# A change to a kernel

A Trainium2 kernel in Tile for eight cores. Each change is traced through the code before it is run; then its result is given, and at the end why.

## The inputs

From the reference program:

~~~python
D_MODEL = 1024
BATCH = 1
SEQ = 512
DEPTH = 1
GRID_W = 64
MIX_WIDTH = D_MODEL
NA_HEADS = 8
NA_WIDTH = MIX_WIDTH // 2
NA_HEAD_DIM = NA_WIDTH // NA_HEADS
NA_WIN_ROWS = 8
NA_WIN_COLS = 16
HG_HEADS = 4
HG_WIDTH = MIX_WIDTH // 4
HG_VAL_DIM = HG_WIDTH // HG_HEADS
HG_KEY_DIM = 64
HG_KWIDTH = HG_HEADS * HG_KEY_DIM
HG_CHUNK = 64
MEM_TOKENS = 256
MEM_HEADS = 4
MEM_WIDTH = MIX_WIDTH // 4
MEM_HEAD_DIM = MEM_WIDTH // MEM_HEADS
IN_SPLITS = (NA_WIDTH, NA_WIDTH, NA_WIDTH,
             HG_KWIDTH, HG_KWIDTH, HG_KWIDTH,
             HG_WIDTH, HG_WIDTH,
             MEM_WIDTH)
IN_WIDTH = sum(IN_SPLITS)
PEER_HEADS = 8
PEER_NKEYS = 128
PEER_TOPK = 16
PEER_QDIM = 256
N_EXPERTS = PEER_NKEYS * PEER_NKEYS
PEER_BLOCK = 128
RMS_EPS = 1e-6
kernel_name = 'hybrid_natten_hgrn2_memxattn_peer_encoder'
_drawn_inputs = setup_float32
def setup_float32(seed: int = 0) -> dict:
    key = jax.random.key(0)
    ks = jax.random.split(key, 16)
    nrm = lambda k, shape, scale: jax.random.normal(k, shape, jnp.float32) * scale
    return {
        'x': nrm(ks[0], (BATCH, SEQ, D_MODEL), 1.0),
        'mem': nrm(ks[1], (BATCH, MEM_TOKENS, D_MODEL), 1.0),
        'attn_norm_g': 1.0 + nrm(ks[2], (DEPTH, D_MODEL), 0.02),
        'w_in': nrm(ks[3], (DEPTH, D_MODEL, IN_WIDTH), D_MODEL ** -0.5),
        'na_rpb': nrm(ks[4], (DEPTH, NA_HEADS, 2 * NA_WIN_ROWS - 1, 2 * NA_WIN_COLS - 1), 0.1),
        'hg_lower_bound': nrm(ks[5], (2, DEPTH + 1, HG_KWIDTH), 0.1),
        'hg_out_norm_g': 1.0 + nrm(ks[6], (DEPTH, HG_WIDTH), 0.02),
        'mem_norm_g': 1.0 + nrm(ks[7], (DEPTH, D_MODEL), 0.02),
        'w_mem_kv': nrm(ks[8], (DEPTH, D_MODEL, 2 * MEM_WIDTH), D_MODEL ** -0.5),
        'w_out': nrm(ks[9], (DEPTH, MIX_WIDTH, D_MODEL), MIX_WIDTH ** -0.5),
        'ffn_norm_g': 1.0 + nrm(ks[10], (DEPTH, D_MODEL), 0.02),
        'peer_w_query': nrm(ks[11], (DEPTH, D_MODEL, PEER_HEADS * PEER_QDIM), D_MODEL ** -0.5),
        'peer_sub_keys': nrm(ks[12], (DEPTH, PEER_HEADS, 2, PEER_NKEYS, PEER_QDIM // 2), (PEER_QDIM // 2) ** -0.5),
        'peer_u': nrm(ks[13], (DEPTH, N_EXPERTS, D_MODEL), D_MODEL ** -0.5),
        'peer_v': nrm(ks[14], (DEPTH, N_EXPERTS, D_MODEL), 0.5),
        'final_norm_g': 1.0 + nrm(ks[15], (D_MODEL,), 0.02),
    }
def setup_float32(seed=0):
    import zlib
    import numpy as np
    out = dict(_drawn_inputs(seed))
    spreads = {}
    factors = {'hg_out_norm_g': 13.135,
     'mem_norm_g': 5.814,
     'final_norm_g': 8.187,
     'na_rpb': 6.743,
     'ffn_norm_g': 3.519}
    for name, (base, spread) in spreads.items():
        noise = np.random.default_rng([zlib.crc32(name.encode()), seed]).standard_normal(out[name].shape)
        drawn = base * np.exp(spread * noise) if base else spread * noise
        out[name] = __import__('jax').numpy.asarray(drawn.astype(out[name].dtype))
    for name, factor in factors.items():
        out[name] = (out[name] * factor).astype(out[name].dtype)
    return out
def setup_inputs():
    return {k: jnp.asarray(v).astype(jnp.bfloat16) for k, v in setup_float32(0).items()}
~~~

## The kernel

This version passes the check below. Parts that the changes do not touch are left out, as marked.

~~~python
import ml_dtypes
import numpy as np
import concourse.bass as bass
from concourse import mybir
BF = mybir.dt.bfloat16
F32 = mybir.dt.float32
I32 = mybir.dt.int32
U32 = mybir.dt.uint32
U16 = mybir.dt.uint16
ALU = mybir.AluOpType
ACT = mybir.ActivationFunctionType
AX = mybir.AxisListType
GROUPS = [list(range(8))]
EPS = 1e-6
def input_shard_spec():
    return {
        "peer_u": (None, ("core_a", "core_b", "hbm"), None),
        "peer_v": (None, ("core_a", "core_b", "hbm"), None),
    }
def _bf(a):
    return np.asarray(a, dtype=np.float32).astype(ml_dtypes.bfloat16)
C_FLIP, C_NAM, C_CAUS, C_IOTA, C_SEL, C_KEY, C_CODE, C_END = 0, 128, 192, 448, 576, 640, 896, 996
CAND_ROWS = [(0, 1, 16), (1, 1, 8), (2, 1, 5), (3, 1, 4), (4, 1, 3), (5, 3, 2), (8, 8, 1)]
NCAND = 50
POOL_NEG = -3.0e38
def _cand_codes():
    code = []
    for a0, na, nb in CAND_ROWS:
        for a in range(a0, a0 + na):
            for b in range(nb):
                code.append(a * 16 + b)
    return np.array(code, dtype=np.int32)
def _table():
    eye = np.eye(128, dtype=np.float32)
# ... lines 35 to 37 left out
    namask = np.tile(np.where(inwin, 0.0, -30000.0)[::-1], (2, 1))
# ... lines 39 to 41 left out
    iota = np.tile(np.arange(128), (128, 1))
    key = np.tile(np.arange(128, dtype=np.int32), (128, 1))
    code = np.tile(_cand_codes(), (128, 1))
# ... lines 45 to 47 left out
        parts = [_bf(flip), _bf(namask), words(causal), _bf(iota),
                 _bf(eye[:, (c % 2) * 64:(c % 2) * 64 + 64]), words(key), words(code)]
        table[c] = np.concatenate(parts, axis=1)
    return table
FRONT = "khSkqhhqbhhqhhhqqShhkQhqhshvghhhhhgkhkq0hhhktvt1r0Hvhtr022hhrz1g120h03zhyz1120z2h13yzm0v2ozbT12tzmmMz3z2mMm3302mmm1m3133mM03xoommxxxxxxxx"
BACK = "wwwwed0123tyyyeuuUUuuUUeeeeuuUeuUeuUeeUueeUueeUueuUUuuUUuUrurUrrrdrurudUdUrrrurudrUUdudurduuduudrduuduududurrudruduududugududurudruuddrrrdgddgdgddggggdgggdgggdggggdggdgggdgggdggggdggdggggdgggdggdgggd0g0g0dg1gd1g12d22dd01d2tdtYt3t333yttYttytytYtffftffyttYttytytYttytfftfYtftffytfytfYtftfytfftfYtftytytYttfytfftfYtftffytfytfYttfytfftfYtftyyfffffffff"
def _emit(done, chains, order, alt):
    need = {c: "" for c in chains}
    queue = list(order)
    free = lambda c: c not in chains or all(t in done for t in need[c].split())
    while set(chains) - {"w"}:
        s = next((s for s in queue if free(s.lower())), None) or next(c for c in chains if free(c))
        if s in queue:
            queue.remove(s)
        c = s.lower()
        if c in chains:
            alt[0] = s != c
            try:
                need[c] = next(chains[c]) or ""
            except StopIteration:
                del chains[c]
def kernel(tc, ins, outs):
    nc = tc.nc
    out = outs[0]
    V, S, P, T = nc.vector, nc.scalar, nc.gpsimd, nc.tensor
    SP = nc.sync
# ... lines 74 to 80 left out
    rpb_d = nc.dram_tensor("rpb_pad", [1, 640], BF)
# ... lines 82 to 84 left out
    def sync_after(inst, earlier, why):
        tc.add_manual_dep(inst.ins, earlier.ins.name,
                          mybir.DependencyInfo(mybir.DependencyClass.Sync, mybir.DependencyReason.DATA), reason=why)
    A2A = "R P S F -> S P R F"
    AG = "R P F -> S P R F"
    with tc.sbuf_pool(name="const", bufs=1) as cp, \
# ... lines 91 to 93 left out
        def bank(shape, dt=F32):
            return pp.tile(shape, dt, name="bk", tag="bk")
        epsc = cp.tile([128, 1], F32, name="epsc")
        ones = cp.tile([128, 128], BF, name="ones")
        startm = cp.tile([128, 8, 32], F32, name="startm")
        gr = cp.tile([28, 128], BF, name="gr")
        ga = cp.tile([8, 128], BF, name="ga")
        glb = cp.tile([2, 128], BF, name="glb")
        spare = pw_pool.tile([128, 512], F32, name="spare")
        def rstd_of(r, ss, n, rows=slice(0, 128)):
            S.activation(out=r, in_=ss, func=ACT.Ln, scale=1.0 / n, bias=epsc[rows, :])
            S.activation(out=r, in_=r, func=ACT.Exp, scale=-0.5)
        tab = cp.tile([128, C_END], BF, name="tab")
        eyet = cp.tile([128, 128], BF, name="eyet")
        eye = eyet[:]
        permt = cp.tile([128, 2, 128], BF, name="permt")
# ... lines 110 to 116 left out
        code = tab[:, C_CODE:C_CODE + 2 * NCAND].bitcast(I32)
        us = bp.tile([128, 16, 1024], BF, name="us")
        uT = bp.tile([128, 8, 2048], BF, name="uT")
        vs = bp.tile([128, 16, 1024], BF, name="vs")
        wo = bp.tile([128, 8, 1024], BF, name="wo")
        wq = bp.tile([128, 8, 256], BF, name="wq")
        sk = bp.tile([128, 2, 128], BF, name="sk")
        xo = bp.tile([64, 1024], BF, name="xo")
        send_na = bp.tile([64, 8, 64], BF, name="send_na")
        send_me = bp.tile([128, 8, 32], BF, name="send_me")
        send_hg = bp.tile([128, 8, 96], BF, name="send_hg")
        gcol = cp.tile([128, 28], F32, name="gcol")
        gme, gff, gfin, hgn = gcol[:, 0:8], gcol[:, 8:16], gcol[:, 16:24], gcol[:, 24:28]
        lbr = cp.tile([128, 2], F32, name="lbr")
        gat = cp.tile([128, 8, 2], BF, name="gat")
        R = slice(64, 128)
# ... lines 133 to 140 left out
        class Exchange:
            def __init__(self, recv, n):
                self.block = tc.collective(replica_groups=GROUPS, shared_outs=list(recv), sems=n)
                self.cc = self.block.__enter__()
                self.n = 0
            def send(self, dst, src, acquire, gather=False):
                sem = self.cc.sems[self.n]
                inc = self.cc.remote_dma_broadcast_einops(dst, src, remote_sem=sem, **({"repeat": AG} if gather else {"rearrange": A2A}))
                self.n += 1
                return lambda: self.cc.wait_inc(sem, inc, acquire=list(acquire))
            def close(self):
                self.block.__exit__(None, None, None)
        def comm(pairs, recv, gather=False):
            ex = Exchange(recv, len(pairs))
            waits = [ex.send(dst, src, recv, gather) for dst, src in pairs]
            for w in waits:
                w()
            ex.close()
        with tc.manual_schedule(), \
             tc.sbuf_pool(name="work", bufs=1) as wp, tc.sbuf_pool(name="rot", bufs=4) as rp:
            hT = wp.tile([128, 8, 512], BF, name="hT")
            eb = wp.tile([128, 512], F32, name="eb")
            xs = wp.tile([128, 4, 1024], BF, name="xs")
            wz = wp.tile([128, 8, 512], BF, name="wz")
            ms = wp.tile([128, 2, 1024], BF, name="ms")
            wk = wp.tile([128, 8, 128], BF, name="wk")
            bt = wp.tile([128, 14, 64], BF, name="bt")
            kn = wp.tile([128, 4, 4, 64], BF, name="kn")
            atm = wp.tile([128, 4, 128], BF, name="atm")
            bm = wp.tile([128, 14, 64], BF, name="bm")
            onesf = wp.tile([128, 128], F32, name="onesf")
            def rows8(dst, nm):
                src = ins[nm] if nm == "final_norm_g" else ins[nm][0]
                P.dma_start(out=dst, in_=src[:].rearrange("(k p) -> k p", p=128) if nm == "final_norm_g" else src.rearrange("(k p) -> k p", p=128))
# ... lines 175 to 187 left out
            def warm(n):
                for _ in range(n):
                    T.matmul(spare[:, 0:128], lhsT=ones[:], rhs=ones[:], start=True, stop=True)
            def wcols(col, st):
                return SP.dma_start(out=wz[:, :, col:col + 64], in_=w_in[:, bass.ds(st, 64)].rearrange("(k p) c -> p k c", p=128))
# ... lines 193 to 221 left out
            big = []
            def throttled(dst, src, depth=3):
                d_ = SP.dma_start(out=dst, in_=src)
                if len(big) >= depth:
                    sync_after(d_, big[-depth], "few loads in flight beside the exchanges")
                big.append(d_)
# ... lines 228 to 238 left out
            junk = cp.tile([128, 1024], BF, name="junk")
            zN = wp.tile([128, 4, 256], BF, name="zN")
            rx = wp.tile([128, 4], F32, name="rx")
            rT = wp.tile([128, 512], F32, name="rT")
            diag = eb[:].rearrange("p (i t) -> p i t", i=4)
            lbf = cp.tile([128, 3], F32, name="lbf")
# ... lines 245 to 250 left out
            def wscale(eng, col, n=64):
                w = wz[:, :, col:col + n].rearrange("p k (c d) -> p k c d", d=2)
                eng.tensor_tensor(out=w, in0=w, in1=gat[:].unsqueeze(2).to_broadcast([128, 8, n // 2, 2]), op=ALU.mult)
# ... lines 254 to 279 left out
            vn = wp.tile([128, 4, 64], BF, name="vn")
# ... lines 281 to 283 left out
            def copier():
                return V.tensor_copy if alt[0] else S.copy
# ... lines 286 to 308 left out
            def gains():
                pgc = bank([128, 28], BF)
                T.transpose(out=pgc[:], in_=gr[:], identity=eye[0:28, 0:28])
                yield
                V.tensor_copy(out=gcol[:], in_=pgc[:])
                done.add("gcol")
                yield
                P.tensor_tensor(out=wk[:], in0=wk[:], in1=gme.unsqueeze(2).to_broadcast([128, 8, 128]), op=ALU.mult)
                done.add("wk")
            def row_scales():
                P.tensor_tensor(out=diag, in0=eye.unsqueeze(1).to_broadcast([128, 4, 128]), in1=rx[:].unsqueeze(2).to_broadcast([128, 4, 128]), op=ALU.mult)
                yield
                prt = bank([128, 4, 128])
                for i in range(4):
                    T.matmul(prt[:, i, :], lhsT=onesf[:], rhs=diag[:, i, :], start=True, stop=True)
                done.add("diag")
                yield
                copier()(out=rT[:], in_=prt[:].rearrange("p a b -> p (a b)"))
                done.add("rT")
            def na_v():
                wscale(V, 0)
                yield
                pzv = bank([128, 4, 64])
                for i in range(4):
                    for k in range(8):
                        T.matmul(pzv[:, i, :], lhsT=hT[:, k, i * 128:(i + 1) * 128], rhs=wz[:, k, 0:64], start=(k == 0), stop=(k == 7))
                    if i % 2:
                        yield
                V.tensor_tensor(out=zN[:, :, 0:64], in0=pzv[:], in1=rx[:].unsqueeze(2).to_broadcast([128, 4, 64]), op=ALU.mult)
                done.add("zv")
            def hgrn():
# ... lines 340 to 345 left out
                fg = wp.tile([128, 256], F32, name="fg")
# ... lines 347 to 352 left out
                lf = wp.tile([128, 256], F32, name="lf")
                S.activation(out=lf[:], in_=fg[:], func=ACT.Ln, scale=lbf[:, 1:2], bias=lbf[:, 0:1])
                yield
                kk = wp.tile([128, 256], F32, name="kk")
                V.tensor_scalar(out=kk[:], in0=fg[:], scalar1=lbf[:, 2:3], scalar2=lbf[:, 1:2], op0=ALU.mult, op1=ALU.add)
                yield
                bb = wp.tile([128, 256], F32, name="bb")
# ... lines 360 to 362 left out
                dl = wp.tile([128, 8, 32], F32, name="dl")
# ... lines 364 to 370 left out
                dd = wp.tile([128, 256], F32, name="dd")
# ... lines 372 to 375 left out
                k2 = wp.tile([128, 256], BF, name="k2")
# ... lines 377 to 380 left out
                decx = wp.tile([128, 32, 16], F32, name="decx")
# ... lines 382 to 395 left out
                eq = wp.tile([128, 256], F32, name="eq")
                ek = wp.tile([128, 256], F32, name="ek")
# ... lines 398 to 409 left out
                kt = wp.tile([128, 256], BF, name="kt")
                V.tensor_tensor(out=kt[:], in0=kk[:], in1=ek[:], op=ALU.mult)
                yield "pqd"
                qt = wp.tile([128, 256], BF, name="qt")
# ... lines 414 to 427 left out
                sst = wp.tile([128, 32, 16], BF, name="sst")
# ... lines 429 to 431 left out
                q2 = wp.tile([128, 512], BF, name="q2")
# ... lines 433 to 437 left out
                osb = wp.tile([128, 4, 64], BF, name="osb")
# ... lines 439 to 460 left out
            qT = wp.tile([64, 512], BF, name="qT")
            kT = wp.tile([64, 512], BF, name="kT")
            ona = wp.tile([128, 4, 64], BF, name="ona")
# ... lines 464 to 479 left out
            def na_bias():
                P.tensor_tensor(out=bm[:], in0=bt[:], in1=namask.unsqueeze(1).to_broadcast([128, 14, 64]), op=ALU.add)
                done.add("bm")
                yield
            def na_tile(i):
# ... lines 485 to 490 left out
                nm = rp.tile([128, 1], F32, name="nm")
                V.tensor_reduce(out=nm[:], in_=psx[:], axis=AX.X, op=ALU.max, negate=True)
                yield
                pr = rp.tile([128, 512], BF, name="pr")
                sm = rp.tile([128, 1], F32, name="sm")
# ... lines 496 to 501 left out
                PTi = rp.tile([128, 4, 128], BF, name="PTi")
# ... lines 503 to 512 left out
            def na_out():
                yield "ona0 ona1 ona2 ona3"
                pna = bank([64, 512], BF)
                for i in range(4):
                    T.transpose(out=pna[:, i * 128:(i + 1) * 128], in_=ona[:, i, :], identity=eye)
                yield
                copier()(out=send_na[:], in_=pna[:].rearrange("p (s t) -> p s t", s=8))
            mT = wp.tile([128, 8, 256], BF, name="mT")
            mkT = wp.tile([64, 256], BF, name="mkT")
            kv = wp.tile([128, 2, 128], BF, name="kv")
            rm = wp.tile([128, 2], F32, name="rm")
            mqT = wp.tile([64, 256], BF, name="mqT")
            zg = wp.tile([64, 256], F32, name="zg")
            sg = wp.tile([64, 256], F32, name="sgate")
            def mem_t():
                for i in range(2):
                    pt = bank([128, 8, 128], BF)
                    for k in range(8):
                        T.transpose(out=pt[:, k, :], in_=ms[:, i, k * 128:(k + 1) * 128], identity=eye)
                    yield
                    copier()(out=mT[:, :, i * 128:(i + 1) * 128], in_=pt[:])
                    yield
                done.add("mT")
            def mem_r():
                for i in range(2):
                    S.activation(out=junk[:], in_=ms[:, i, :], func=ACT.Square, accum_out=rm[:, i:i + 1])
                    yield
                rstd_of(rm[:], rm[:], 1024)
                done.add("rm")
# ... lines 542 to 567 left out
            def mem_kv():
# ... lines 569 to 574 left out
                for i in range(2):
                    S.activation(out=kv[:, i, :], in_=pkv[:, i, :], func=ACT.Copy, scale=rm[:, i:i + 1])
                yield
                pmk = bank([64, 256], BF)
                for i in range(2):
                    T.transpose(out=pmk[:, i * 128:(i + 1) * 128], in_=kv[:, i, 0:64], identity=eye)
                yield
                copier()(out=mkT[:], in_=pmk[:])
                yield "mq"
                pms = bank([128, 2, 256])
                for i in range(2):
                    T.matmul(pms[:, i, :], lhsT=mqT[:, i * 128:(i + 1) * 128], rhs=mkT[:], start=True, stop=True)
                yield
                nmm = wp.tile([128, 2], F32, name="nmm")
                V.tensor_reduce(out=nmm[:], in_=pms[:], axis=AX.X, op=ALU.max, negate=True)
                yield
                smm = wp.tile([128, 2], F32, name="smm")
                mp = wp.tile([128, 2, 256], BF, name="mp")
                for i in range(2):
                    S.activation(out=mp[:, i, :], in_=pms[:, i, :], func=ACT.Exp, bias=nmm[:, i:i + 1], accum_out=smm[:, i:i + 1])
                    yield
                V.reciprocal(out=smm[:], in_=smm[:])
# ... lines 597 to 600 left out
                for i in range(2):
                    for m in range(2):
                        T.transpose(out=pmt[:, m, i * 128:(i + 1) * 128], in_=mp[:, i, m * 128:(m + 1) * 128], identity=eye)
                yield
                mPT = wp.tile([128, 2, 256], BF, name="mPT")
# ... lines 606 to 612 left out
            def keys():
                pst = bank([128, 2, 128], BF)
                for c in range(2):
                    T.transpose(out=pst[:, c, :], in_=sk[:, c, :], identity=eye)
                yield
                V.tensor_copy(out=skT[:], in_=pst[:])
            def hg_norm():
                yield "hg sg gcol"
                mixed[0].send(recv_hg[R], send_hg[R], [recv_hg])()
                yield
                h4 = lambda a: a.rearrange("p (h t) -> p h t", h=4)
                rv = recv_hg[R].rearrange("p (h q) t -> p h q t", q=2)
                V.tensor_tensor(out=h4(hgo[R]), in0=rv[:, :, 0, 0:64], in1=rv[:, :, 1, 0:64], op=ALU.add)
# ... lines 626 to 628 left out
                V.tensor_tensor(out=h4(hg2[R]).rearrange("p h (q t) -> p h q t", q=2), in0=rv[:, :, :, 64:96],
                                in1=hgn[R].unsqueeze(2).unsqueeze(3).to_broadcast([64, 4, 2, 32]), op=ALU.mult)
                yield
                phs = bank([128, 256])
                T.matmul(phs[R, :], lhsT=ones[R, 0:64], rhs=hsq[R, :], start=True, stop=True, tile_position=(64, 64))
                yield
                V.tensor_tensor(out=hgo[R], in0=hgo[R], in1=hg2[R], op=ALU.mult)
                yield
                rstd_of(hrs[R], phs[R, :], 64, rows=R)
                yield
                V.tensor_tensor(out=mixT[R, 0:4, :], in0=h4(hgo[R]), in1=h4(hrs[R]), op=ALU.mult)
            def keep_warm():
                while "d0" not in done:
                    warm(3)
                    yield
            mixed.append(Exchange([recv_hg, mixT[R, 4:8, :], mixT[0:64]], 3))
            skT = bp.tile([128, 2, 128], BF, name="skT")
            _emit(done, dict(h=hgrn(), q=z_qi(), s=row_scales(), k=na_qk(), b=na_bias(), v=na_v(), g=gains(), t=mem_t(), r=mem_r(),
                             z=mem_z(), x=hg_norm(), m=mem_kv(), o=na_out(), y=keys(), **{str(i): na_tile(i) for i in range(4)}, w=keep_warm()), FRONT, alt)
        with tc.manual_schedule(), \
             tc.sbuf_pool(name="workb", bufs=1, reuse_waits="tile") as wp, \
             tc.sbuf_pool(name="rotb", bufs=2, reuse_waits="tile") as rp:
            banks = [spare] + [bank([128, 512]) for _ in range(7)]
            def at(n, shape, dt=F32):
                size = int(np.prod(shape[1:]))
                ap = banks[n][0:shape[0], :]
                ap = ap.bitcast(dt) if dt != F32 else ap
                names = "abc"[:len(shape) - 1]
                ap = ap[:, 0:size]
                if len(shape) == 2:
                    return ap
                return ap.rearrange("p (%s) -> p %s" % (" ".join(names), " ".join(names)), **dict(zip(names[1:], shape[2:])))
            def u_chain():
                for n in range(32):
                    e, hf = n // 2, n % 2
                    pt = at((2, 3, 7, 1)[n % 4] if n < 12 else (2, 3, 7)[n % 3], [128, 4, 128], BF)
                    for k in range(4):
                        T.transpose(out=pt[:, k, :], in_=us[:, e, (hf * 4 + k) * 128:(hf * 4 + k + 1) * 128], identity=eye)
                    yield
                    copier()(out=uT[:, hf * 4:hf * 4 + 4, e * 128:(e + 1) * 128], in_=pt)
                    done.add("u%d" % n)
                    yield
            gelus = []
            x1T = wp.tile([128, 8, 64], F32, name="x1T")
            h2T = wp.tile([128, 8, 8, 64], BF, name="h2T")
            def mix():
                px = [at(6, [128, 4, 64]), at(4, [128, 4, 64])]
                def px_add(lhs, rhs, first, last):
                    for dt in range(8):
                        T.matmul(px[dt // 4][:, dt % 4, :], lhsT=lhs[:, dt * 128:(dt + 1) * 128], rhs=rhs, start=first and dt % 4 == 0,
                                 stop=last, skip_group_check=True)
                px_add(xo, eye[0:64, 0:64], True, False)
                yield
                ex = mixed[0]
                w0 = ex.send(mixT[R, 4:8, :].rearrange("p h (q t) -> p (h q) t", q=2), send_me[R], [mixT[R, 4:8, :]])
                w1 = ex.send(mixT[0:64], send_na[:], [mixT[0:64]])
                w0()
                w1()
                ex.close()
                yield
                for r in (4, 5, 6, 7, 0, 1, 2, 3):
                    px_add(wo[:, r, :], mixT[:, r, :], False, r == 3)
                    if r in (7, 3):
                        yield
                xsq = wp.tile([128, 8, 64], BF, name="xsq")
                xg = wp.tile([128, 8, 64], F32, name="xg")
                for h in range(2):
                    hs, gs_ = slice(h * 4, h * 4 + 4), slice(4 - h * 4, 8 - h * 4)
                    S.activation(out=xsq[:, hs], in_=px[h], func=ACT.Square)
                    V.tensor_tensor(out=xg[:, gs_], in0=px[1 - h], in1=gff[:, gs_].unsqueeze(2).to_broadcast([128, 4, 64]), op=ALU.mult)
                    yield
                pss = at(5, [128, 64])
                for k in range(8):
                    T.matmul(pss, lhsT=ones[:], rhs=xsq[:, k, :], start=(k == 0), stop=(k == 7))
                yield
                r1 = wp.tile([128, 64], F32, name="r1")
                rstd_of(r1[:], pss, 1024)
                yield
                h2m = wp.tile([128, 8, 64], BF, name="h2m")
                ex = Exchange([h2T[:]], 2)
                waits = []
                for h in range(2):
                    hs = slice(h * 4, h * 4 + 4)
                    i_ = V.tensor_tensor(out=h2m[:, hs], in0=xg[:, hs], in1=r1[:].unsqueeze(1).to_broadcast([128, 4, 64]), op=ALU.mult)
                    yield
                    waits.append(ex.send(h2T[:, :, hs].rearrange("p r k t -> p r (k t)"), h2m[:, hs].rearrange("p k t -> p (k t)"),
                                         [h2T[:, :, hs]], gather=True))
                    yield
                gelus.append(i_)
                for w in waits:
                    w()
                ex.close()
                done.add("h2")
                yield
                copier()(out=x1T[:, 0:4], in_=px[0])
                yield
                copier()(out=x1T[:, 4:8], in_=px[1])
                done.add("x1")
            ge = wp.tile([128, 16, 8, 64], BF, name="ge")
            def dense1():
                for e in range(16):
                    yield "h2 qp u11 u%d u%d" % (2 * e, 2 * e + 1)
                    pa = at(e % 2, [128, 8, 64])
                    for k in range(8):
                        T.matmul(pa, lhsT=uT[:, k, e * 128:(e + 1) * 128], rhs=h2T[:, :, k, :], start=(k == 0), stop=(k == 7))
                        done.add("d0")
                        if k == 3:
                            yield
                    yield
                    g_ = S.activation(out=ge[:, e], in_=pa, func=ACT.Gelu)
                    done.add("ge%d" % e)
                    d_ = SP.dma_start(out=vs[:, e:e + 1, :], in_=v_sh[e * 128:(e + 1) * 128, :].rearrange("(e p) d -> p e d", p=128))
                    sync_after(d_, gelus[max(0, e - 1)], "spread the loads of v")
                    gelus.append(g_)
                done.add("d1")
            pkTr = []
            def routing():
                yield "h2 x1"
                qph = wp.tile([128, 2, 512], BF, name="qph")
                qpl = wp.tile([128, 2, 512], BF, name="qpl")
                for c in range(2):
                    pqp = at(4 + c, [128, 8, 64])
                    for k in range(8):
                        T.matmul(pqp, lhsT=wq[:, k, c * 128:(c + 1) * 128], rhs=h2T[:, :, k, :], start=(k == 0), stop=(k == 7))
# ... lines 753 to 755 left out
                    yield
                    V.tensor_tensor(out=qpl[:, c, :], in0=pqf, in1=qph[:, c, :], op=ALU.subtract)
                    if c == 1:
                        done.add("qp")
                    yield
                scv = wp.tile([128, 8, 128], F32, name="scv")
                top = wp.tile([128, 4, 2, 16], F32, name="top")
                for i2 in range(2):
                    psc = at(4 + i2, [128, 4, 128])
                    for ii in range(2):
                        for c in range(2):
                            cs = slice((i2 * 2 + ii) * 128, (i2 * 2 + ii + 1) * 128)
                            T.matmul(psc[:, ii * 2 + c, :], lhsT=qph[:, c, cs], rhs=skT[:, c, :], start=True, stop=False)
                            T.matmul(psc[:, ii * 2 + c, :], lhsT=qpl[:, c, cs], rhs=skT[:, c, :], start=False, stop=True)
                    yield
                    V.scalar_tensor_tensor(out=scv[:, i2 * 4:i2 * 4 + 4, :].bitcast(I32), in0=psc.bitcast(I32), scalar=-128,
                                           in1=key.unsqueeze(1).to_broadcast([128, 4, 128]), op0=ALU.bitwise_and, op1=ALU.bitwise_or)
                    yield
                def top16(js, src, dst):
                    for j in js:
                        V.max(out=dst(j)[:, 0:8], in_=src(j))
                    for j in js:
                        V.match_replace(out=src(j), in_to_replace=dst(j)[:, 0:8], in_values=src(j), imm_value=POOL_NEG)
                    for j in js:
                        V.max(out=dst(j)[:, 8:16], in_=src(j))
                for half in range(2):
                    top16(range(half * 4, half * 4 + 4), lambda j: scv[:, j, :], lambda j: top[:, j // 2, j % 2, :])
                    yield
                tki = wp.tile([128, 128], I32, name="tki")
                V.tensor_scalar(out=tki[:], in0=top[:].rearrange("p a b c -> p (a b c)").bitcast(I32), scalar1=127, scalar2=None, op0=ALU.bitwise_and)
                tkb = wp.tile([128, 4, 2, 16], BF, name="tkb")
                V.tensor_copy(out=tkb[:].rearrange("p a b c -> p (a b c)"), in_=tki[:])
                cand = wp.tile([128, 4, NCAND], F32, name="cand")
                off = 0
                for a0, na, nb in CAND_ROWS:
                    o = cand[:, :, off:off + na * nb].rearrange("p i (a b) -> p i a b", a=na)
                    V.tensor_tensor(out=o, in0=top[:, :, 0, a0:a0 + na].unsqueeze(3).to_broadcast([128, 4, na, nb]),
                                    in1=top[:, :, 1, 0:nb].unsqueeze(2).to_broadcast([128, 4, na, nb]), op=ALU.add)
                    off += na * nb
                V.scalar_tensor_tensor(out=cand[:].bitcast(I32), in0=cand[:].bitcast(I32), scalar=-256,
                                       in1=code.unsqueeze(1).to_broadcast([128, 4, NCAND]), op0=ALU.bitwise_and, op1=ALU.bitwise_or)
                best = wp.tile([128, 4, 16], F32, name="best")
                top16(range(4), lambda i: cand[:, i, :], lambda i: best[:, i, :])
                yield
                gx = wp.tile([128, 4, 16], F32, name="gx")
                V.tensor_tensor(out=gx[:], in0=best[:], in1=best[:, :, 0:1].to_broadcast([128, 4, 16]), op=ALU.subtract)
                bi = best[:].rearrange("p a b -> p (a b)").bitcast(I32)
                ca = wp.tile([128, 2, 64], I32, name="ca")
                V.tensor_scalar(out=ca[:, 0, :], in0=bi, scalar1=4, scalar2=15, op0=ALU.logical_shift_right, op1=ALU.bitwise_and)
                V.tensor_scalar(out=ca[:, 1, :], in0=bi, scalar1=15, scalar2=None, op0=ALU.bitwise_and)
                cab = wp.tile([128, 2, 64, 2], BF, name="cab")
                V.tensor_copy(out=cab[:], in_=ca[:].unsqueeze(3).to_broadcast([128, 2, 64, 2]))
                pick = wp.tile([128, 4, 3, 16], BF, name="pick")
                yield
                S.activation(out=gx[:], in_=gx[:], func=ACT.Exp)
                yield
                gs = wp.tile([128, 4], F32, name="gs")
                ohs = [rp.tile([128, 4, 16, 16], BF, name="oh") for _ in range(2)]
                for c in range(2):
                    V.tensor_tensor(out=ohs[c][:].rearrange("p i k (a d) -> p (i k) a d", d=2), in0=cab[:, c].unsqueeze(2).to_broadcast([128, 64, 8, 2]),
                                    in1=iota[:, 0:16].rearrange("p (a d) -> p a d", d=2).unsqueeze(1).to_broadcast([128, 64, 8, 2]), op=ALU.is_equal)
                for c in range(2):
                    V.tensor_tensor(out=ohs[c][:], in0=ohs[c][:], in1=tkb[:, :, c, :].unsqueeze(2).to_broadcast([128, 4, 16, 16]), op=ALU.mult)
                for c in range(2):
                    with nc.allow_low_precision(reason="one nonzero integer below 128 per sum"):
# ... lines 821 to 823 left out
                V.reciprocal(out=gs[:], in_=gs[:])
                V.tensor_tensor(out=pick[:, :, 2, :], in0=gx[:], in1=gs[:].unsqueeze(2).to_broadcast([128, 4, 16]), op=ALU.mult)
                pick2 = wp.tile([128, 4, 2, 48], BF, name="pick2")
                V.tensor_copy(out=pick2[:], in_=pick[:].rearrange("p i a c -> p i (a c)").unsqueeze(2).to_broadcast([128, 4, 2, 48]))
                yield
                picks = wp.tile([128, 8, 3, 16], BF, name="picks")
                comm([(picks[:].rearrange("p r a c -> p r (a c)"), pick2[:].rearrange("p i q c -> p (i q) c"))], [picks[:]])
                yield
                pko = wp.tile([128, 3, 8, 16], BF, name="pko")
                V.tensor_copy(out=pko[:], in_=picks[:].rearrange("p r a c -> p a r c"))
                yield
                ppk = at(4, [128, 3, 64])
                for a in range(3):
                    T.matmul(ppk[:, a, :], lhsT=pko[:, a].rearrange("p r c -> p (r c)"), rhs=sel, start=True, stop=True)
                yield
                pkT = wp.tile([128, 3, 64, 2], BF, name="pkT")
                pkTr.append(pkT)
                V.tensor_copy(out=pkT[:], in_=ppk.unsqueeze(3).to_broadcast([128, 3, 64, 2]))
                done.add("pk")
            grecvs = {}
            def gates():
                for q in range(4):
                    yield "pk"
                    pkT = pkTr[0]
                    ts = slice(q * 16, q * 16 + 16)
                    ob = wo[:, q % 2 * 4:q % 2 * 4 + 2, :].rearrange("p a (b c) -> p (a b) c", c=128)
                    oa = wo[:, q % 2 * 4 + 2:q % 2 * 4 + 4, :].rearrange("p a (b c) -> p (a b) c", c=128)
                    io = iota.rearrange("p (a d) -> p a d", d=2).unsqueeze(1).to_broadcast([128, 16, 64, 2])
                    dup = lambda a: pkT[:, a, ts, :].unsqueeze(2).to_broadcast([128, 16, 64, 2])
                    ob4 = ob.rearrange("p t (a d) -> p t a d", d=2)
                    oa4 = oa.rearrange("p t (a d) -> p t a d", d=2)
                    V.tensor_tensor(out=ob4, in0=io, in1=dup(1), op=ALU.is_equal)
                    yield
                    V.tensor_tensor(out=oa4, in0=io, in1=dup(0), op=ALU.is_equal)
                    yield
                    V.tensor_tensor(out=oa4, in0=oa4, in1=dup(2), op=ALU.mult)
                    yield
                    gsend = rp.tile([128, 8, 16, 16], BF, name="gsend", tag="gs")
                    grecv = us[:, 2 * q:2 * q + 2, :].rearrange("p a (b c) -> p (a b) c", c=256).rearrange("p r (e t) -> p r e t", e=16)
                    for t4 in range(4):
                        pg = at(4 + t4 % 2, [128, 4, 128])
                        for t in range(4):
                            T.matmul(pg[:, t, :], lhsT=ob[:, t4 * 4 + t, :], rhs=oa[:, t4 * 4 + t, :], start=True, stop=True)
                        yield
                        copier()(out=gsend[:].rearrange("p s e t -> p t s e")[:, t4 * 4:t4 * 4 + 4],
                                 in_=pg.rearrange("p t (s e) -> p t s e", s=8))
                        yield ("u15" if t4 == 3 else None)
                    comm([(grecv.rearrange("p r e t -> p r (e t)"), gsend[:].rearrange("p s e t -> p s (e t)"))], [grecv])
                    grecvs[q] = grecv
                    done.add("gr%d" % q)
            def gate_mult(q):
                ts = slice(q * 16, q * 16 + 16)
                for e0 in range(0, 16, 4):
                    yield "gr%d ge%d" % (q, e0 + 3)
                    V.tensor_tensor(out=ge[:, e0:e0 + 4, :, ts], in0=ge[:, e0:e0 + 4, :, ts],
                                    in1=grecvs[q][:, :, e0:e0 + 4].rearrange("p r e t -> p e r t"), op=ALU.mult)
                    done.add("gm%d.%d" % (q, e0))
                done.add("gm%d" % q)
            parts = [(0, 32), (32, 48), (48, 64)]
            pieces = [(h, d4) for h in range(3) for d4 in range(2)]
            uflat = uT[:].rearrange("p a b -> p (a b)")
            def ybuf(p):
                n = parts[pieces[p][0]]
                size = 8 * 4 * (n[1] - n[0])
                return [uflat[:, (2 * p + i) * 1024:(2 * p + i) * 1024 + size].rearrange("p (r d t) -> p r d t", r=8, d=4) for i in range(2)]
            def py_at(n):
                t0, t1 = parts[n // 8]
                return at(n % 2, [128, 8, t1 - t0])
            def dense2():
                for n in range(24):
                    t0, t1 = parts[n // 8]
                    dt = n % 8
                    py = py_at(n)
                    for e in range(16):
                        if e % 8 == 0:
                            need = ["gm%d.%d" % (q, e4) for q in range(t0 // 16, t1 // 16) for e4 in (e, e + 4)] if dt == 0 else []
                            if e == 0:
                                need += ["d1"] + (["y%d" % (n - 2)] if n > 1 else [])
                            yield " ".join(need)
                        T.matmul(py, lhsT=vs[:, e, dt * 128:(dt + 1) * 128], rhs=ge[:, e, :, t0:t1], start=(e == 0), stop=(e == 15))
                    done.add("m%d" % n)
            def sends():
                for p in range(6):
                    ysend, yrecv = ybuf(p)
                    for dd_ in range(4):
                        n = p * 4 + dd_
                        yield "m%d" % n
                        copier()(out=ysend[:, :, dd_, :], in_=py_at(n))
                        done.add("y%d" % n)
                    yield
                    comm([(yrecv.rearrange("p r d t -> p r (d t)"), ysend.rearrange("p s d t -> p s (d t)"))], [yrecv])
                    done.add("s%d" % p)
            def finish():
                for p, (h, d4) in enumerate(pieces):
                    yield "s%d x1%s" % (p, " gm3" if h else "")
                    t0, t1 = parts[h]
                    nt = t1 - t0
                    dts = slice(d4 * 4, d4 * 4 + 4)
                    psum_ss = at(3, [nt, 1])
                    pyo = [at((6, 4, 6)[h] + i, [nt, 4, 128], BF) for i in range(2)]
                    if p == 0:
                        S.preload_act_table_set("natural_log_exp_and_others")
                    pyt = at(2, [128, 4, nt])
                    yrecv = ybuf(p)[1]
                    for r in range(8):
                        T.matmul(pyt, lhsT=eye, rhs=yrecv[:, r], start=(r == 0), stop=(r == 7))
                    yield
                    x2 = rp.tile([128, 4, nt], F32, name="x2%d" % h)
                    V.tensor_tensor(out=x2[:], in0=pyt, in1=x1T[:, dts, t0:t1], op=ALU.add)
                    yield
                    x2s = rp.tile([128, 4, nt], BF, name="x2s%d" % h)
                    S.activation(out=x2s[:], in_=x2[:], func=ACT.Square)
                    yield
                    x2h = rp.tile([128, 4, nt], BF, name="x2h%d" % h)
                    V.tensor_tensor(out=x2h[:], in0=x2[:], in1=gfin[:, dts].unsqueeze(2).to_broadcast([128, 4, nt]), op=ALU.mult)
                    yield
                    for dd_ in range(4):
                        T.matmul(psum_ss, lhsT=x2s[:, dd_, :], rhs=ones[:, 0:1], start=(d4 == 0 and dd_ == 0), stop=(d4 == 1 and dd_ == 3))
                    for dd_ in range(4):
                        T.transpose(out=pyo[d4][:, dd_, :], in_=x2h[:, dd_, :], identity=eye)
                    yield
                    if d4 == 0:
                        continue
                    r2 = rp.tile([nt, 1], F32, name="r2%d" % h)
                    rstd_of(r2[:], psum_ss, 1024, rows=slice(0, nt))
                    yield
                    yo = uflat[0:nt, 12288 + h * 1024:13312 + h * 1024].rearrange("p (a b) -> p a b", a=8)
                    S.activation(out=yo[:, 0:4, :], in_=pyo[0], func=ACT.Copy, scale=r2[:])
                    V.tensor_scalar(out=yo[:, 4:8, :], in0=pyo[1], scalar1=r2[:], scalar2=None, op0=ALU.mult)
                    yield
                    ya = (us[0:nt, 8:16, :], us[0:nt, 0:8, :], wo[0:nt])[h]
                    comm([(ya, yo.rearrange("p a b -> p (a b)"))], [ya], gather=True)
                    yield
                    SP.dma_start(out=out[0].rearrange("(r t) d -> t r d", r=8)[t0:t1], in_=ya)
            _emit(done, dict(e=mix(), u=u_chain(), d=dense1(), r=routing(), g=gates(), **{str(q): gate_mult(q) for q in range(4)},
                             t=dense2(), y=sends(), f=finish(), w=keep_warm()), BACK, alt)
~~~

## The check

Each version is built for the chip and then run in the instruction-level simulator with its race detector on. The run must end, and the outputs must be finite and agree with the reference within bounds. A version can fail by a data race, a semaphore race, a deadlock, NaN or inf, wrong values, a read of memory that it has not written, or a refusal by the build. The simulator fills memory that was never written with NaN and refuses most reads of bytes that still belong to an earlier tile. Tile gives a tile its slot at its first write; tiles of one tag take their slots in the order in which the code first writes them, while other ready work may be reordered; a deadlock over slots is found when the kernel is built.

## Change 1, to the kernel above

~~~diff
--- before.py
+++ after.py
@@ -670,6 +670,8 @@
                     yield
             gelus = []
             x1T = wp.tile([128, 8, 64], F32, name="x1T")
+            CT = 8
+            x1g = wp.tile([128, 8, 2, 8, CT], BF, name="x1g")
             h2T = wp.tile([128, 8, 8, 64], BF, name="h2T")
             def mix():
                 px = [at(6, [128, 4, 64]), at(4, [128, 4, 64])]
@@ -723,6 +725,10 @@
                 copier()(out=x1T[:, 0:4], in_=px[0])
                 yield
                 copier()(out=x1T[:, 4:8], in_=px[1])
+                x1c = wp.tile([128, 2, 8, CT], BF, name="x1c")
+                P.tensor_copy(out=x1c[:, 0], in_=x1T[:, :, 64 - CT:64])
+                P.tensor_tensor(out=x1c[:, 1], in0=x1T[:, :, 64 - CT:64], in1=x1c[:, 0], op=ALU.subtract)
+                comm([(x1g[:].rearrange("p r c k t -> p r (c k t)"), x1c[:].rearrange("p c k t -> p (c k t)"))], [x1g[:]], gather=True)
                 done.add("x1")
             ge = wp.tile([128, 16, 8, 64], BF, name="ge")
             def dense1():
@@ -879,13 +885,25 @@
                                     in1=grecvs[q][:, :, e0:e0 + 4].rearrange("p r e t -> p e r t"), op=ALU.mult)
                     done.add("gm%d.%d" % (q, e0))
                 done.add("gm%d" % q)
-            parts = [(0, 32), (32, 48), (48, 64)]
-            pieces = [(h, d4) for h in range(3) for d4 in range(2)]
+            parts = [(0, 32), (32, 56), (56, 64)]
+            pieces = [(0, 0, 4), (0, 4, 8), (1, 0, 4), (1, 4, 8), (2, 0, 3), (2, 3, 6), (2, 6, 8)]
             uflat = uT[:].rearrange("p a b -> p (a b)")
-            def ybuf(p):
-                n = parts[pieces[p][0]]
-                size = 8 * 4 * (n[1] - n[0])
-                return [uflat[:, (2 * p + i) * 1024:(2 * p + i) * 1024 + size].rearrange("p (r d t) -> p r d t", r=8, d=4) for i in range(2)]
+            used = [0]
+            def carve(n):
+                used[0] += n
+                return uflat[:, used[0] - n:used[0]]
+            ybuf = []
+            for h, a, b in pieces:
+                nt, nd = parts[h][1] - parts[h][0], b - a
+                rd = lambda ap: ap.rearrange("p (r d t) -> p r d t", r=8, d=nd)
+                sd = carve(8 * nd * nt)
+                if h < 2:
+                    ybuf.append((rd(sd), rd(carve(8 * nd * nt))))
+                else:
+                    ybuf.append((sd.rearrange("p (d r t) -> p r d t", d=nd, r=8), rd(carve(64 * nd * nt))))
+            yos = [carve(1024) for _ in range(3)]
+            yas = [us[0:parts[0][1], 8:16, :], us[0:parts[1][1] - parts[1][0], 0:8, :]]
+            tail = []
             def py_at(n):
                 t0, t1 = parts[n // 8]
                 return at(n % 2, [128, 8, t1 - t0])
@@ -896,64 +914,83 @@
                     py = py_at(n)
                     for e in range(16):
                         if e % 8 == 0:
-                            need = ["gm%d.%d" % (q, e4) for q in range(t0 // 16, t1 // 16) for e4 in (e, e + 4)] if dt == 0 else []
+                            need = ["gm%d.%d" % (q, e4) for q in range(t0 // 16, (t1 + 15) // 16) for e4 in (e, e + 4)] if dt == 0 else []
                             if e == 0:
                                 need += ["d1"] + (["y%d" % (n - 2)] if n > 1 else [])
                             yield " ".join(need)
                         T.matmul(py, lhsT=vs[:, e, dt * 128:(dt + 1) * 128], rhs=ge[:, e, :, t0:t1], start=(e == 0), stop=(e == 15))
                     done.add("m%d" % n)
             def sends():
-                for p in range(6):
-                    ysend, yrecv = ybuf(p)
-                    for dd_ in range(4):
-                        n = p * 4 + dd_
+                yield "d1 u31 gr3"
+                tail.append(Exchange([b[1] for b in ybuf] + yas, 9))
+                for p, (h, a, b) in enumerate(pieces):
+                    ysend, yrecv = ybuf[p]
+                    for dd_ in range(b - a):
+                        n = h * 8 + a + dd_
                         yield "m%d" % n
                         copier()(out=ysend[:, :, dd_, :], in_=py_at(n))
                         done.add("y%d" % n)
                     yield
-                    comm([(yrecv.rearrange("p r d t -> p r (d t)"), ysend.rearrange("p s d t -> p s (d t)"))], [yrecv])
+                    if h < 2:
+                        w = tail[0].send(yrecv.rearrange("p r d t -> p r (d t)"), ysend.rearrange("p s d t -> p s (d t)"), [yrecv])
+                    else:
+                        w = tail[0].send(yrecv.rearrange("p r d t -> p r (d t)"), ysend.rearrange("p r d t -> p (d r t)"), [yrecv], gather=True)
+                    yield
+                    w()
                     done.add("s%d" % p)
             def finish():
-                for p, (h, d4) in enumerate(pieces):
+                for p, (h, a, b) in enumerate(pieces):
+                    t0, t1 = parts[h]
+                    nt, nd = t1 - t0, b - a
+                    rows = 8 * nt if h == 2 else nt
+                    psum_ss = at(3, [rows, 1])
+                    pyt = at(2, [128, nd, rows])
+                    if h == 2:
+                        for c in range(2):
+                            T.matmul(pyt.rearrange("p k (r t) -> p k r t", r=8), lhsT=eye, rhs=x1g[:, :, c, a:b, :].rearrange("p r k t -> p k r t"),
+                                     start=(c == 0), stop=False, skip_group_check=True)
                     yield "s%d x1%s" % (p, " gm3" if h else "")
-                    t0, t1 = parts[h]
-                    nt = t1 - t0
-                    dts = slice(d4 * 4, d4 * 4 + 4)
-                    psum_ss = at(3, [nt, 1])
-                    pyo = [at((6, 4, 6)[h] + i, [nt, 4, 128], BF) for i in range(2)]
+                    pyo = [at((6, 4, 6)[h] + i, [rows, 4, 128], BF) for i in range(2)]
                     if p == 0:
                         S.preload_act_table_set("natural_log_exp_and_others")
-                    pyt = at(2, [128, 4, nt])
-                    yrecv = ybuf(p)[1]
+                    yrecv = ybuf[p][1]
                     for r in range(8):
-                        T.matmul(pyt, lhsT=eye, rhs=yrecv[:, r], start=(r == 0), stop=(r == 7))
-                    yield
-                    x2 = rp.tile([128, 4, nt], F32, name="x2%d" % h)
-                    V.tensor_tensor(out=x2[:], in0=pyt, in1=x1T[:, dts, t0:t1], op=ALU.add)
-                    yield
-                    x2s = rp.tile([128, 4, nt], BF, name="x2s%d" % h)
-                    S.activation(out=x2s[:], in_=x2[:], func=ACT.Square)
-                    yield
-                    x2h = rp.tile([128, 4, nt], BF, name="x2h%d" % h)
-                    V.tensor_tensor(out=x2h[:], in0=x2[:], in1=gfin[:, dts].unsqueeze(2).to_broadcast([128, 4, nt]), op=ALU.mult)
-                    yield
-                    for dd_ in range(4):
-                        T.matmul(psum_ss, lhsT=x2s[:, dd_, :], rhs=ones[:, 0:1], start=(d4 == 0 and dd_ == 0), stop=(d4 == 1 and dd_ == 3))
-                    for dd_ in range(4):
-                        T.transpose(out=pyo[d4][:, dd_, :], in_=x2h[:, dd_, :], identity=eye)
-                    yield
-                    if d4 == 0:
+                        T.matmul(pyt, lhsT=eye, rhs=yrecv[:, r], start=(r == 0 and h < 2), stop=(r == 7), skip_group_check=True)
+                    yield
+                    x2 = pyt
+                    if h < 2:
+                        x2 = rp.tile([128, nd, rows], F32, name="x2%d" % p)[:]
+                        V.tensor_tensor(out=x2, in0=pyt, in1=x1T[:, a:b, t0:t1], op=ALU.add)
+                    yield
+                    x2s = rp.tile([128, nd, rows], BF, name="x2s%d" % p)
+                    S.activation(out=x2s[:], in_=x2, func=ACT.Square)
+                    yield
+                    x2h = rp.tile([128, nd, rows], BF, name="x2h%d" % p)
+                    V.tensor_tensor(out=x2h[:], in0=x2, in1=gfin[:, a:b].unsqueeze(2).to_broadcast([128, nd, rows]), op=ALU.mult)
+                    yield
+                    for dt in range(a, b):
+                        T.matmul(psum_ss, lhsT=x2s[:, dt - a, :], rhs=ones[:, 0:1], start=(dt == 0), stop=(dt == 7))
+                    for dt in range(a, b):
+                        T.transpose(out=pyo[dt // 4][:, dt % 4, :], in_=x2h[:, dt - a, :], identity=eye)
+                    yield
+                    if b < 8:
                         continue
-                    r2 = rp.tile([nt, 1], F32, name="r2%d" % h)
-                    rstd_of(r2[:], psum_ss, 1024, rows=slice(0, nt))
-                    yield
-                    yo = uflat[0:nt, 12288 + h * 1024:13312 + h * 1024].rearrange("p (a b) -> p a b", a=8)
+                    r2 = rp.tile([rows, 1], F32, name="r2%d" % h)
+                    rstd_of(r2[:], psum_ss, 1024, rows=slice(0, rows))
+                    yield
+                    yof = yos[h][0:rows]
+                    yo = yof.rearrange("p (a b) -> p a b", a=8)
                     S.activation(out=yo[:, 0:4, :], in_=pyo[0], func=ACT.Copy, scale=r2[:])
                     V.tensor_scalar(out=yo[:, 4:8, :], in0=pyo[1], scalar1=r2[:], scalar2=None, op0=ALU.mult)
                     yield
-                    ya = (us[0:nt, 8:16, :], us[0:nt, 0:8, :], wo[0:nt])[h]
-                    comm([(ya, yo.rearrange("p a b -> p (a b)"))], [ya], gather=True)
-                    yield
-                    SP.dma_start(out=out[0].rearrange("(r t) d -> t r d", r=8)[t0:t1], in_=ya)
+                    dst = out[0].rearrange("(r t) d -> t r d", r=8)[t0:t1]
+                    if h < 2:
+                        w = tail[0].send(yas[h], yof, [yas[h]], gather=True)
+                        yield
+                        w()
+                        SP.dma_start(out=dst, in_=yas[h])
+                    else:
+                        tail[0].close()
+                        SP.dma_start(out=out[0].rearrange("(r t) d -> r t d", r=8)[:, t0:t1], in_=yof)
             _emit(done, dict(e=mix(), u=u_chain(), d=dense1(), r=routing(), g=gates(), **{str(q): gate_mult(q) for q in range(4)},
                              t=dense2(), y=sends(), f=finish(), w=keep_warm()), BACK, alt)
~~~

### Trace

1. The hunks in order.
 - Hunk 1 adds `x1g` [128,8,2,8,8] BF in `wp`.
 - Hunk 2 adds `x1c`, two Pool ops and a gather `comm` before `done.add("x1")`.
 - Hunk 3 sets token parts to 32/24/8, makes seven pieces, carves `uT` into send, receive and `yos` buffers, and places `yas` in `us`.
 - Hunk 4 rounds the gate range of `dense2` up. `sends` opens one `Exchange` with 9 semaphores after "d1 u31 gr3", and part 2 is gathered rather than exchanged.
 - Hunk 5 rewrites `finish`: for h == 2, 64 rows on every core, x1 seeded into bank 2 by matmul, x2 read from PSUM, a local output write, and the block closed.

2. Does the carving of `uflat` overlap or overrun 16384 elements? Part 0 takes 8·4·32 = 1024, four times: 4096. Part 1 takes 8·4·24 = 768, four times: 7168. Part 2 takes 192+1536, 192+1536 and 128+1024: 11776. `yos` adds 3072, giving 14848. Every range is disjoint and used once, so no receive buffer is reused.

3. Is the space sum at risk? The second scope lists about 48.6 KB in `workb`. In `rotb`, `oh` and `gs` take 12288 bytes and the x2, x2s and x2h tags 2·5632 = 11264, with a few bytes of r2. That is about 72 KB. The front scope, at the same depth over the same outer pools, lists about 71 KB in `work` plus at least 8 KB in `rot` (four slots of `pr` and `PTi`), about 79 KB. The front scope is the larger, so the growth fits.

4. Hunk 2: `x1T[:, :, 56:64]` is [128,8,8], as is `x1c[:, 0]`. Both halves of `x1T` are written by the copier just before. Pool reads SBUF only. The second Pool op reads partitions its own core wrote, so the Trainium skill's warning about a different Q7 core's partitions does not apply. F is 2·8·8 = 128, and `x1g` viewed as p r (c k t) matches. `comm` waits and closes before "x1". `mix` has already closed the h2 exchange, and `routing` opens its own only after x1, so blocks do not nest.

5. `dense2` gates: part 0 uses q 0,1. Part 1, 32 to 56, uses range(2, 71//16 = 4), so 2 and 3. Part 2 uses range(3, 79//16 = 4), so 3. Without the rounding, part 1's need would leave out q = 3, the gates of token 48; with it, every read of `ge` is preceded by its multiply.

6. Emission: `sends` waits for d1, u31, gr3. gr3 comes from `gates`, which needs pk and u15; pk needs h2 and x1. None needs a y or s token. `dense2` at n = 2 needs y0, which `sends` gives after m0. Pieces give n = 0..3, 4..7, 8..15, then 16..18, 19..21, 22..23: all 24. No cycle appears in the tokens.

7. Semaphores: seven sends in `sends` and two gathers in `finish` make 9, matching `Exchange(..., 9)`. `self.n` advances in emission order, which is the same on all cores. Each wait follows its own send, and each semaphore serves one send. A wait k depends only on the same k-th send of the peers, so no two sends feed one wait.

8. Suspicion: `yas[1]` is `us[0:24, 0:8, :]`, which is also `grecv`, and the block opens after gr3, perhaps before the gate multiplies that read it. Can a peer write early? A peer sends into `yas[1]` after finishing piece 3, which waits s3, needing this core's piece 3. That piece follows matmuls reading `ge` for q = 2 and 3, and part 0 already needed q = 0 and 1 over every e. All 16 multiplies thus precede this core's send, hence the peer's write. For `yas[0]`, `us[:, 8:16]`, the last readers are the transposes closed by u31. The `uT` receive areas are closed by d1. Ordered through the data chain.

9. Part 2 layout: `sd` is stored (d r t); copies write [:, :, dd_, :], an r-by-t block. The send flattens to d r t contiguously, nd·64 elements. The receive holds 8·nd·64 and splits to t = 64. Summing eight r gives y for the 64 rows in r,t order. The x1 seed permutes to k r t, three free dims, matching `pyt` viewed as k (r t). Row r·8+t goes to out r, 56+t. Values agree.

10. PSUM bank 2 for piece 4: c = 0 has start, 192 columns; c = 1 and the eight receives accumulate. For h < 2 start falls on r == 0. The seed is emitted after the earlier piece's reads, and those are tracked reads of the bank tile. For pieces 4 to 6 Scalar Square and Vector multiply both read bank 2, where the Trainium skill says even two reads from different engines collide. Tile serializes two engines on one bank of one tensor, so this closes. The Vector op has one PSUM input.

11. `psum_ss` in bank 3 starts at dt 0 and stops at dt 7 across three pieces; nothing else writes that bank meanwhile. The transposes go to banks 6 and 7, dt 3 to bank 6 and dt 4,5 to bank 7; a transpose clears only flags and nothing accumulates there. The part 1 copies use banks 4 and 5 after gm3.

12. The last DMA writes out[:, 56:64] as [8,8,1024] from `yof` [64,1024]. Element counts match, 65536, but the shapes differ, and the DRAM side cannot merge r with t (64·1024 against 8·1024). Does the builder accept it? The Trainium skill does not say whether shapes must match. It does warn about an SBUF side stepping partitions in a later dim, but the source as written has partitions in dim 0 only. It stays open as a builder risk. Likewise a gather from 24 partitions is new; no stated rule forbids it.

13. Left-out lines in `routing` and others do not touch the changed names. `close` runs after s6 and after both gathers' waits, since `finish` reaches piece 6 last. `yos[2]` is written before its DMA by two engines, both tracked.

14. No certain fault was found. The riskiest access is the open block's claim on `yas[1]` while gates still read it, closed by the need "gm2, gm3" in `dense2` before piece 3 can be sent. What remains is the unequal shape in the final store. The forecast is a pass.

Verdict before the run: it passes the check (chance of passing: 72 in 100).

### Result

The version passed the check.

## Why change 1 passed

A near version produced NaN or inf:

~~~text
concourse.bass_interp.WorkerFailure: Worker process crashed during simulation: 3 (exit code 1)
Worker 3 raised bass_rust.NonfiniteError: x1c_1009 has 34 nan elements, 0.20751953125%
~~~

From that version to this one:

~~~diff
--- before.py
+++ after.py
@@ -672,5 +672,5 @@
             x1T = wp.tile([128, 8, 64], F32, name="x1T")
             CT = 8
-            x1g = wp.tile([128, 8, 8, CT], F32, name="x1g")
+            x1g = wp.tile([128, 8, 2, 8, CT], BF, name="x1g")
             h2T = wp.tile([128, 8, 8, 64], BF, name="h2T")
             def mix():
@@ -726,7 +726,8 @@
                 yield
                 copier()(out=x1T[:, 4:8], in_=px[1])
-                x1c = wp.tile([128, 8, CT], F32, name="x1c")
-                P.tensor_copy(out=x1c[:], in_=x1T[:, :, 64 - CT:64])
-                comm([(x1g[:].rearrange("p r k t -> p r (k t)").bitcast(BF), x1c[:].rearrange("p k t -> p (k t)").bitcast(BF))], [x1g[:]], gather=True)
+                x1c = wp.tile([128, 2, 8, CT], BF, name="x1c")
+                P.tensor_copy(out=x1c[:, 0], in_=x1T[:, :, 64 - CT:64])
+                P.tensor_tensor(out=x1c[:, 1], in0=x1T[:, :, 64 - CT:64], in1=x1c[:, 0], op=ALU.subtract)
+                comm([(x1g[:].rearrange("p r c k t -> p r (c k t)"), x1c[:].rearrange("p c k t -> p (c k t)"))], [x1g[:]], gather=True)
                 done.add("x1")
             ge = wp.tile([128, 16, 8, 64], BF, name="ge")
@@ -940,29 +941,31 @@
             def finish():
                 for p, (h, a, b) in enumerate(pieces):
-                    yield "s%d x1%s" % (p, " gm3" if h else "")
                     t0, t1 = parts[h]
                     nt, nd = t1 - t0, b - a
                     rows = 8 * nt if h == 2 else nt
                     psum_ss = at(3, [rows, 1])
+                    pyt = at(2, [128, nd, rows])
+                    if h == 2:
+                        for c in range(2):
+                            T.matmul(pyt.rearrange("p k (r t) -> p k r t", r=8), lhsT=eye, rhs=x1g[:, :, c, a:b, :].rearrange("p r k t -> p k r t"),
+                                     start=(c == 0), stop=False, skip_group_check=True)
+                    yield "s%d x1%s" % (p, " gm3" if h else "")
                     pyo = [at((6, 4, 6)[h] + i, [rows, 4, 128], BF) for i in range(2)]
                     if p == 0:
                         S.preload_act_table_set("natural_log_exp_and_others")
-                    pyt = at(2, [128, nd, rows])
                     yrecv = ybuf[p][1]
                     for r in range(8):
-                        T.matmul(pyt, lhsT=eye, rhs=yrecv[:, r], start=(r == 0), stop=(r == 7))
-                    yield
-                    x2 = rp.tile([128, nd, rows], F32, name="x2%d" % p)
+                        T.matmul(pyt, lhsT=eye, rhs=yrecv[:, r], start=(r == 0 and h < 2), stop=(r == 7), skip_group_check=True)
+                    yield
+                    x2 = pyt
                     if h < 2:
-                        V.tensor_tensor(out=x2[:], in0=pyt, in1=x1T[:, a:b, t0:t1], op=ALU.add)
-                    else:
-                        split = lambda ap: ap.rearrange("p k (r t) -> p k r t", r=8)
-                        V.tensor_tensor(out=split(x2[:]), in0=split(pyt), in1=x1g[:, :, a:b, :].rearrange("p r k t -> p k r t"), op=ALU.add)
+                        x2 = rp.tile([128, nd, rows], F32, name="x2%d" % p)[:]
+                        V.tensor_tensor(out=x2, in0=pyt, in1=x1T[:, a:b, t0:t1], op=ALU.add)
                     yield
                     x2s = rp.tile([128, nd, rows], BF, name="x2s%d" % p)
-                    S.activation(out=x2s[:], in_=x2[:], func=ACT.Square)
+                    S.activation(out=x2s[:], in_=x2, func=ACT.Square)
                     yield
                     x2h = rp.tile([128, nd, rows], BF, name="x2h%d" % p)
-                    V.tensor_tensor(out=x2h[:], in0=x2[:], in1=gfin[:, a:b].unsqueeze(2).to_broadcast([128, nd, rows]), op=ALU.mult)
+                    V.tensor_tensor(out=x2h[:], in0=x2, in1=gfin[:, a:b].unsqueeze(2).to_broadcast([128, nd, rows]), op=ALU.mult)
                     yield
                     for dt in range(a, b):
~~~

The place most likely to break was the broadcast of the x1 tail. In the near version `x1c` was F32 and sent as `x1c[:].rearrange("p k t -> p (k t)").bitcast(BF)`, so the collective read each fp32 word as two bf16 values. The lower one holds 16 mantissa bits, and about one pattern in 256 has an all-ones exponent and so is NaN or, rarely, inf.

The message fits: 34 elements are 0.20751953125% of 16384, which is 128·128, the bf16 count; the tile has only 8192 fp32 elements. Of 8192 low halves about 32 should have that exponent, so the x1 values themselves are very likely finite. The rule comes from the message: the simulator judges elements in the dtype they are accessed as.

The passing version holds only real bf16 numbers. `P.tensor_copy(out=x1c[:, 0], ...)` rounds x1, and the `ALU.subtract` into `x1c[:, 1]` keeps the remainder. Both halves are finite, and the two `T.matmul` seeds with `lhsT=eye` over `c` add them back in fp32 PSUM, so x1 returns to within bf16 rounding of the remainder. `start=(c == 0)` and `start=(r == 0 and h < 2)` keep that seed under the eight receives. Whether the near version's copied bits would be harmless on a chip is not run.

The trace in hindsight. Step 1 counts five hunks; the diff has four, and the rewrite of `finish` is in the fourth. Step 8 gives one wrong reason, named below. The deciding send is in step 4, which checked shape, size 128 and partitions but not which bit patterns the collective would read; step 9 checked the sum. The reason the bf16 split exists was therefore missed, though the split itself was accepted rightly.

Step 8 closes the `uT` receive areas "by d1", a token for this core's emission order only, and its data chain does not cover them: as far as printed, a peer's first push there needs this core's gate exchanges but not the end of its `dense1`. What keeps a peer's push back is presumably the block opened after it with those buffers in `shared_outs`, behaviour that is not printed. Step 13 rests on left-out lines.

The result settles step 12's doubts, for build and simulator: the [64,1024] source against the [8,8,1024] output view, and the gather from 24 partitions, were accepted. The carve total of 14848 in step 2 recounts correctly.

To carry over. When fp32 data is sent through a bf16 `bitcast`, check that the low halves cannot read as NaN under the simulator's finite check; a high part plus a bf16 remainder, added back in fp32, avoids that.
